# A change to a kernel

A Trainium2 kernel in raw Bass. Each change is traced through the code before it is run; then its result is given, and at the end why.

## The inputs

From the reference program:

~~~python
D_MODEL = 1024
BATCH = 1
SEQ = 512
DEPTH = 1
GRID_W = 64
CTX_LEN = 256
N_BRANCH = 4
MIX_WIDTH = D_MODEL // N_BRANCH
POOL_WINDOWS = (2, 4, 8, 16)
POOL_GROUPS = len(POOL_WINDOWS)
FNET_GROUPS = 4
HYENA_ORDER = 2
HYENA_BANDS = 16
HYENA_POS_DIM = 1 + 2 * HYENA_BANDS
HYENA_FILTER_HIDDEN = 64
HYENA_DECAY_TARGET = 1e-2
HYENA_FAST_DECAY = 0.3
HYENA_SLOW_DECAY = 1.5
HYENA_DECAY_SHIFT = 0.05
SHORT_CONV = 3
NA_HEAD_DIM = 64
NA_HEADS = MIX_WIDTH // NA_HEAD_DIM
NA_WIN_H = 8
NA_WIN_W = 16
FFN_HIDDEN = 2816
EPS = 1e-6
NEG_INF = -1e30
POOL_OFF = 0
FNET_OFF = POOL_OFF + MIX_WIDTH
HYENA_OFF = FNET_OFF + MIX_WIDTH
NA_OFF = HYENA_OFF + 3 * MIX_WIDTH
GATE_OFF = NA_OFF + 3 * MIX_WIDTH
IN_WIDTH = GATE_OFF + N_BRANCH * D_MODEL
N_MIXERS = 2
N_META = 16
FOX_HEADS = 16
FOX_HEAD_DIM = D_MODEL // FOX_HEADS
FOX_Q_BLOCK = 128
HGRN_EXPAND = 128
HGRN_HEADS = D_MODEL // HGRN_EXPAND
HGRN_DK = HGRN_EXPAND
HGRN_DV = D_MODEL // HGRN_HEADS
HGRN_CHUNK = 64
def setup_inputs(seed=0):
    out = dict(first_inputs(seed))
    for name, value in second_inputs(seed + 1).items():
        if name != "x":
            out[name + "_2"] = value
    return out
def setup_inputs(seed=0):
    import zlib
    import numpy as np
    out = dict(_drawn_inputs(seed))
    spreads = {}
    factors = {'ctx': 3.453,
     'b_mod': 4.329,
     'norm1_g': 8.0,
     'norm2_g': 7.646,
     'pool_scale': 8.0,
     'hyena_conv_b': 8.0,
     'hyena_filt_w1': 5.405,
     'hyena_filt_b1': 8.0,
     'hyena_filt_w2': 5.805,
     'hyena_filt_b2': 8.0,
     'hyena_filt_w3': 5.415,
     'hyena_filt_b3': 8.0,
     'hyena_freq': 8.0,
     'na_rpb': 8.0,
     'ffn_conv_b': 8.0,
     'attn_norm_2': 8.0,
     'ffn_norm_2': 3.906,
     'final_norm_2': 2.888,
     'fox_q_norm_2': 8.0,
     'fox_k_norm_2': 8.0}
    for name, (base, spread) in spreads.items():
        noise = np.random.default_rng([zlib.crc32(name.encode()), seed]).standard_normal(out[name].shape)
        drawn = base * np.exp(spread * noise) if base else spread * noise
        out[name] = jnp.asarray(drawn.astype(out[name].dtype))
    for name, factor in factors.items():
        out[name] = (out[name] * factor).astype(out[name].dtype)
    return out
~~~

## The kernel

This version passes the check below. Parts that the changes do not touch are left out, as marked.

~~~python
import math
import numpy as np
import concourse.bass as bass
from concourse import mybir
from concourse.alu_op_type import AluOpType as ALU
F32 = mybir.dt.float32
F32R = mybir.dt.float32r
ACT = mybir.ActivationFunctionType
AX = mybir.AxisListType
L = 512
NT = 528
D = 1024
# ... lines 13 to 24 left out
VOFF = {}
NV = 0
for _name, _n in VEC:
    VOFF[_name] = NV
# ... lines 29 to 34 left out
class Queue:
    def __init__(self, sem):
        self.sem, self.items, self.last = sem, [], None
    def put(self, fn, after=(), chain=True, sem=None, amount=1):
        waits = [t for t in after if t is not None]
        if chain and self.last is not None:
            waits.append(self.last)
        for t in waits:
            t.used = True
        tok = Tok(fn, waits, sem or self.sem, amount)
# ... lines 45 to 65 left out
def build(nc, A, out):
    U8 = 1024
    base = (nc.sbuf_base + 31) // 32 * 32
    def sbt(name, shape, dt, off):
        return nc.alloc_sbuf_tensor_at(name, shape, dt, offset=base + off)
    PS = nc.alloc_psum_tensor("PS", [128, 4096], F32)
    def bank(b, n=512, p0=0, p1=128, off=0):
        return PS[p0:p1, b * 512 + off:b * 512 + off + n]
    def sem(name):
        return nc.alloc_semaphore(name)
    PE, V, S, G, SP = (Queue(sem(n)) for n in ("s_pe", "s_dve", "s_act", "s_pool", "s_sp"))
    def mm(o, l, r, start, stop, after=()):
        NPE[0] += 2 if l.dtype == F32 else 1
        return PE.put(lambda e: e.matmul(o, l, r, start=start, stop=stop), after, chain=False)
    def tr(o, i, ident, after=()):
        NPE[0] += 1
        return PE.put(lambda e: e.transpose(o, i, ident), after, chain=False)
    def act(o, i, f, after=(), bias=None, scale=1.0, accum=None):
        kw = {} if bias is None else {"bias": bias}
        if accum is not None:
            kw["accum_out"] = accum
        return S.put(lambda e: e.activation(o, i, f, scale=scale, **kw), after)
    def tt(o, a, b, op, after=(), q=None):
        return (q or V).put(lambda e: e.tensor_tensor(o, a, b, op), after)
    def ts(o, a, s1, s2, op0, op1=None, after=(), q=None):
        if op1 is None:
            return (q or V).put(lambda e: e.tensor_scalar(o, a, s1, None, op0), after)
        return (q or V).put(lambda e: e.tensor_scalar(o, a, s1, s2, op0, op1), after)
    def stt(o, a, s, b, op0, op1, after=()):
        return V.put(lambda e: e.scalar_tensor_tensor(o, a, s, b, op0, op1), after)
    def cp(o, a, after=(), q=None):
        return (q or V).put(lambda e: e.tensor_copy(o, a), after)
    def rcp(o, a, after=()):
        return V.put(lambda e: e.reciprocal(o, a), after)
    def rmax(o, a, after=(), negate=False):
        return V.put(lambda e: e.tensor_reduce(o, a, AX.X, ALU.max, negate=negate), after)
    def memset(q, o, v, after=()):
        return q.put(lambda e: e.memset(o, v), after)
    nload = [0]
    def load(dst, src, after=(), q=None):
        nload[0] += 1
        s = sem(f"ld{nload[0]}")
        return (q or SP).put(lambda e: e.dma_start(dst, src), after, chain=False, sem=s, amount=16)
    VT = sbt("VT", [128, NV], F32, 0)
    ID = sbt("ID", [128, 128], F32, 1024 + 128)
    ONE = sbt("ONE", [128, 128], F32, 1664)
    MASK = sbt("MASK", [128, 128], F32, 2176)
    MODT = sbt("MODT", [128, 96], F32, 2688)
    SM = sbt("SM", [128, 256], F32, 3072)
    CACT = sbt("CACT", [128, 16], F32, 4096)
    CTMP = sbt("CTMP", [128, 16], F32, 4160)
    RST = sbt("RST", [128, 528], F32, 4224)
    FIX = 6400
    assert NV * 4 <= 1152
    WS = sbt("WS", [128, 3, 2048], F32, FIX)
    WH = sbt("WH", [128, 2, 2048], F32R, FIX + 24 * U8)
    WL = sbt("WL", [128, 2, 2048], F32R, FIX + 40 * U8)
    XO = FIX + 56 * U8
    XH = sbt("XH", [128, 8, NT], F32R, XO)
    XL = sbt("XL", [128, 8, NT], F32R, XO + 16896)
    SQ = sbt("SQ", [128, 8, NT], F32, XO + 16896)
    ZO = XO + 33792
    HH = sbt("HH", [128, 22, L], F32R, ZO)
    HL = sbt("HL", [128, 22, L], F32R, ZO + 45056)
    X = sbt("X", [128, 8, L], F32, ZO + 90112)
    TO = ZO + 90112 + 16384
    T = [sbt(f"T{i}", [128, L], F32, TO + 2048 * i) for i in range(3)]
    assert base + TO + 3 * 2048 <= nc.sbuf_usable_end, (base + TO + 6144, nc.sbuf_usable_end)
    def vec(name, i=0, p0=0, p1=128):
        c = VOFF[name] + i
        return VT[p0:p1, c:c + 1]
    A1, AC, A2, AF, QG, MOD1 = 0, 8, 16, 24, 32, 40
    t_vec = load(VT[:, :], A["vecs"])
    t_id = load(ID[:, :], A["ident"])
    t_mask = load(MASK[:, :], A["causal"])
    t_one = memset(G, ONE[:, :], 1.0)
    w_in = A["w_in"].rearrange("(k p) n -> p k n", p=128)
    w_mod = A["w_mod"].rearrange("(k p) n -> p k n", p=128)
# ... lines 144 to 149 left out
    u_in = A["ffn_w_in"].rearrange("(k p) n -> p k n", p=128)
    u_out = A["ffn_w_out"].rearrange("(k p) n -> p k n", p=128)
    chunks = []
    def cols(w, c, n, raw=False, k0=0, k1=8):
        chunks.append((raw, k1 - k0, n, [(0, w[:, k0:k1, c:c + n])]))
    for i in range(8):
# ... lines 156 to 166 stand in the diff
    for f in range(22):
        chunks.append((False, 8, 256, [(0, w_up[:, :, 128 * f:128 * f + 128]),
                                       (128, w_up[:, :, 2816 + 128 * f:2816 + 128 * f + 128])]))
    for m in range(8):
        for h in range(2):
            cols(w_dn, 128 * m, 128, k0=11 * h, k1=11 * h + 11)
    for i in range(16):
        cols(f_in, 256 * i, 256)
    cols(f_in, 4096, 16)
    for i in range(4):
        cols(f_out, 256 * i, 256)
    for f in range(22):
        chunks.append((False, 8, 256, [(0, u_in[:, :, 128 * f:128 * f + 128]),
                                       (128, u_in[:, :, 2816 + 128 * f:2816 + 128 * f + 128])]))
    for m in range(8):
        for h in range(2):
            cols(u_out, 128 * m, 128, k0=11 * h, k1=11 * h + 11)
    s_ws = [[sem(f"s_ws{i}_{j}") for j in range(2)] for i in range(3)]
    class Stream:
        def __init__(self):
            self.at = -1
# ... lines 188 to 190 left out
            self.left = {}
# ... lines 192 to 195 left out
        def loads(self):
            while self.loaded < len(chunks):
                j = self.loaded
                if j >= 3 and j - 3 not in self.left:
                    return
                raw, nk, n, parts = chunks[j]
                after = self.left[j - 3] if j >= 3 else []
                view = WS[:, j % 3, 0:nk * n].rearrange("p (k n) -> p k n", k=nk)
                toks = []
                for x, (c, src) in enumerate(parts):
                    w = src.shape[2]
                    dst = view[:, :, c:c + w]
                    toks.append(SP.put(lambda e, dst=dst, src=src: e.dma_start(dst, src), after, chain=False,
                                       sem=s_ws[j % 3][x], amount=16))
                self.landed[j] = toks
                self.loaded += 1
        def convert(self, j):
            raw, nk, n, parts = chunks[j]
            if raw or j in self.conv:
# ... lines 215 to 219 left out
            src = WS[:, j % 3, 0:size]
            h = act(WH[:, q % 2, 0:size], src, ACT.Copy, after=[*self.landed[j], old])
            lo = tt(WL[:, q % 2, 0:size], src, WH[:, q % 2, 0:size].bitcast(F32), ALU.subtract, after=[h, old])
            self.conv[j] = (h, lo, q)
            self.left[j] = [h, lo]
            self.nconv += 1
        def next(self):
# ... lines 227 to 233 stand in the diff
            self.loads()
            self.convert(j)
            if j + 1 < len(chunks):
                if j + 1 in self.landed:
                    self.convert(j + 1)
            self.loads()
            raw, nk, n, parts = chunks[j]
            if raw:
                v = WS[:, j % 3, 0:nk * n].rearrange("p (k n) -> p k n", k=nk)
                return v, None, self.landed[j]
            s = self.place[j]
            vh = WH[:, s, 0:nk * n].rearrange("p (k n) -> p k n", k=nk)
            vl = WL[:, s, 0:nk * n].rearrange("p (k n) -> p k n", k=nk)
# ... lines 247 to 252 stand in the diff
        free[b] = []
        return r
    def nextbank(banks=(0, 1, 2)):
        ring[0] += 1
        return banks[ring[0] % len(banks)]
    def prod(o, terms, after=(), first=True, last=True):
        n = len(terms)
        for i, (lh, ll, rh, rl) in enumerate(terms):
            t = mm(o, lh, rh, first and i == 0, False, after if i == 0 else ())
            t = mm(o, lh, rl, False, False)
            t = mm(o, ll, rh, False, last and i == n - 1)
        return t
    def prod32(o, terms, after=()):
        n = len(terms)
        for i, (l, r) in enumerate(terms):
            t = mm(o, l, r, i == 0, i == n - 1, after if i == 0 else ())
        return t
    def split(hi, lo, full, after=()):
# ... lines 271 to 301 stand in the diff
    cc0 = VOFF["cc"]
    s = act(CACT[:, :], VT[:, cc0:cc0 + 16], ACT.Silu, after=[t_vec])
    t_cact = s
    CA = CACT[:, :].rearrange("p (j k) -> p j k", j=2)
    MT = MODT[:, :].rearrange("p (m j) -> p m j", j=2)
    MODB = 7
    t_mod = {}
    def modchunk(i):
        w, _, ready = W.next()
        fr = take(MODB)
        for m in range(2):
            for k in range(8):
                t = mm(bank(MODB, 2, off=2 * (2 * i + m)), w[:, k, 128 * m:128 * m + 128], CA[:, :, k],
                       k == 0, k == 7, [*ready, t_cact, *fr] if k == 0 else ())
        for m in range(2):
            mb = 2 * i + m
            v = ts(MODT[:, 2 * mb:2 * mb + 2], bank(MODB, 2, off=2 * mb), vec("b_mod", mb), None, ALU.add,
# ... lines 319 to 324 stand in the diff
    KR = zone("KR", [128, 4, L], F32, 0)
    KI = zone("KI", [128, 4, L], F32, 8)
    FC = zone("FC", [128, 4, 1024], F32, 16)
    FH = zone("FH", [128, 4, 2, L], F32, 32)
    FP = zone("FP", [128, 4, L], F32, 48)
    FM = zone("FM", [128, 4, L], F32, 56)
# ... lines 331 to 336 left out
    FK = zone("FK", [64, L], F32, 77)
    FS1 = zone("FS1", [65, L], F32, 79)
    FAB = zone("FAB", [128, 2, L], F32, 81)
    FN = zone("FN", [128, 2, 256], F32, 85)
    l_ft = load(FT[:, :], A["feats"])
    l_w1 = load(FW1[:, :], A["filt_w1"])
# ... lines 343 to 350 stand in the diff
        ts(FK[:, :], FA[:, :], 1.0 / TWO_PI, MAGIC, ALU.mult, ALU.add)
        ts(FK[:, :], FK[:, :], -MAGIC, None, ALU.add)
        for c in (C1, C2, C3):
            stt(FA[:, :], FK[:, :], -c, FA[:, :], ALU.mult, ALU.add)
        c = ts(FA[:, :], FA[:, :], 3.1415925, -3.1415925, ALU.min, ALU.max)
# ... lines 356 to 366 stand in the diff
    for p in range(4):
        for o in range(2):
            b = nextbank()
            t = mm(bank(b), FS1[:, 128 * p:128 * p + 128], FW3[:, 512 * o:512 * o + 512], True, True,
                   [s2, one_row, l_w3, *take(b)])
            hv = FH[:, p, o, :]
            v = tt(hv.rearrange("p (d c) -> p d c", d=2), bank(b).rearrange("p (d c) -> p d c", d=2),
                   FD[:, p, :].unsqueeze(1).broadcast_to([128, 2, 256]), ALU.mult, after=[t, l_fd])
# ... lines 375 to 382 stand in the diff
        c = stt(FN[:, o, :], FN[:, o, :], EPS, bank(absb[o], 256, off=256), ALU.add, ALU.add)
        c = rcp(FN[:, o, :], FN[:, o, :])
        free[absb[o]] = [c]
    hm = {}
    for p in range(4):
        for o in range(2):
# ... lines 389 to 411 stand in the diff
        v = tt(SM[:, col:col + 8], SM[:, col:col + 8], VT[:, g1:g1 + 8], ALU.mult)
    t_a1 = v
    def scal(col):
        return lambda k: SM[:, col + k:col + k + 1]
    def vecs(name):
        return lambda k: vec(name, k)
    def modcol(part, j=0):
# ... lines 419 to 430 stand in the diff
    def terms_t(w, wl, tok, XX=(XH, XL)):
        return [(XX[0][:, k, tok[0]:tok[1]], XX[1][:, k, tok[0]:tok[1]], w[:, k, :], wl[:, k, :])
                for k in range(8)]
    def flat(x):
        return [t for y in x for t in y]
# ... lines 436 to 438 left out
    PU = zone("PU", [128, 2, NT], F32, 47.75)
    FU = zone("FU", [128, 2, L], F32, 43.75)
    HV = zone("HV", [128, 6, L], F32, 52)
    Q1 = zone("Q1", [128, 2, L], F32, 64)
    K1 = zone("K1", [128, 2, L], F32, 68)
# ... lines 444 to 451 stand in the diff
        stt(dst[:, 1:L], src[:, 0:L - 1], w[0], dst[:, 1:L], ALU.mult, ALU.add, [a])
        return stt(dst[:, 0:L - 1], src[:, 1:L], w[2], dst[:, 0:L - 1], ALU.mult, ALU.add)
    pj = {}
# ... lines 455 to 463 stand in the diff
                    pj["fnet", m] = v = act(FU[:, m, :], bank(b), ACT.Copy, [t, t_z])
                elif i < 5:
                    c = 2 * (i - 2) + m
                    pj["hy", c] = v = conv3(HV[:, c, :], bank(b), [vec("conv_w", 6 * x + c) for x in range(3)],
                                            vec("conv_b", c), [t, t_fpe])
                elif i == 5:
                    pj["q", m] = v = act(Q1[:, m, :], bank(b), ACT.Copy, [t], scale=0.125)
                else:
                    pj["k", m] = v = act(K1[:, m, :], bank(b), ACT.Copy, [t])
                free[b] = [v]
            if i == 6:
                for m in range(2):
                    b = nextbank()
                    t = prod(bank(b, 256), terms(w, wl, 128 * m, tok=(0, 256), XX=(HCH, HCL)),
                             [*ready, *flat(cn), *take(b)])
                    pj["kc", m] = v = act(KC[:, m, :], bank(b, 256), ACT.Copy, [t])
                    free[b] = [v]
        else:
            for c in range(4):
                b = nextbank()
                t = prod(bank(b, 256), terms_t(w, wl, (128 * c, 128 * c + 128)), [*ready, *take(b)])
                pj["v", c] = v = act(V1[:, c, :], bank(b, 256), ACT.Copy, [t])
                free[b] = [v]
            for c in range(2):
                b = nextbank()
# ... lines 489 to 500 stand in the diff
    CLS = zone("CLS", [128, 4, 1024], F32, 24)
    CC = zone("CC", [128, 256], F32, 110.25)
    AB = zone("AB", [128, 4, 2, 256], F32, 88)
    l_cls = load(CLS[:, :, :], A["four_l"].rearrange("(k p) n -> p k n", p=128), [t_pe_proj], G)
    l_cc = load(CC[:, :], A["four_c"], [t_pe_proj], G)
    ab = {}
    for tb in range(4):
        b = nextbank()
        fr = take(b)
        for fb in range(2):
            t = mm(bank(b, 256, off=256 * fb), FU[:, fb, 128 * tb:128 * tb + 128], CC[:, :], True, True,
                   [l_cc, pj["fnet", 0], pj["fnet", 1], *fr])
        ab[tb] = v = cp(AB[:, tb, :, :].rearrange("p f n -> p (f n)"), bank(b), [t, pj["fnet", 1]])
        free[b] = [v]
    ysplit = {}
    for fb in range(2):
        b = nextbank()
        t = prod32(bank(b), [(AB[:, tb, fb, 128 * x:128 * x + 128], CLS[:, tb, 512 * x:512 * x + 512])
                             for tb in range(4) for x in range(2)], [l_cls, ab[3], *take(b)])
        v = cp(T[0][:, :], bank(b), [t])
        free[b] = [v]
# ... lines 522 to 530 left out
    P2 = zone("P2", [128, 2, NT], F32, 24)
    P4 = zone("P4", [128, 2, NT], F32, 28.5)
    P8 = zone("P8", [128, NT], F32, 33)
# ... lines 534 to 536 left out
    l_cnt = load(CNT[:, :, :], A["inv_cnt"], [t_pe_proj], G)
    l_pw = load(PW[:, :, :], A["pool_wd"], [t_pe_proj], G)
    for m in range(2):
        v = tt(P2[:, m, 1:528], PU[:, m, 0:527], PU[:, m, 1:528], ALU.add, [pj["pool", 0], pj["pool", 1], t_fn, m2])
    for m in range(2):
        tt(P4[:, m, 2:527], P2[:, m, 1:526], P2[:, m, 3:528], ALU.add)
    tt(P8[:, 4:525], P4[:, 1, 2:523], P4[:, 1, 6:527], ALU.add)
    tt(PR[64:128, 1, :], P8[64:128, 4:516], P8[64:128, 12:524], ALU.add)
# ... lines 545 to 553 left out
        free[b] = [c]
# ... lines 555 to 658 left out
    def na_scores(n):
# ... lines 660 to 663 left out
        fr = [*take(b), *take(b + 1), pj["q", h // 2], pj["k", h // 2], pj["kc", h // 2]]
        mm(bank(b), q, K1[a0:a1, h // 2, :], True, True, fr)
        return mm(bank(b + 1, 256), q, KC[a0:a1, h // 2, :], True, True)
    def na_soften(n, t):
# ... lines 668 to 672 left out
        v = tt(tile[:, 0:512], bank(b), BM[:, h, s0:s0 + 512], ALU.add, [t, t_bm, old, t_hs[0]])
        c = cp(tile[:, 512:768], bank(b + 1, 256))
        free[b] = [c]
        free[b + 1] = [c]
        return softmax(tile, 768, AT[:, n % 4, :], None, [])
    def na_pt(n, p):
        fr = [*take(2), *take(3), p]
        for c in range(6):
            t = tr(PS[:, 1024 + 128 * c:1152 + 128 * c], NTP[n % 3][:, 128 * c:128 * c + 128], ID[:, :], fr)
        pe_tr[n] = t
        s = act(NPT[n % 2][:, :, :].rearrange("p c q -> p (c q)"), PS[:, 1024:1792], ACT.Copy,
                [t, pv_last.get(n - 2)])
        free[2] = free[3] = [s]
        return s
    def na_values(n, ready):
# ... lines 688 to 690 left out
        fr = [ready, *take(b), *[pj["v", c] for c in range(4)], pj["vc", 1]]
        for c in range(6):
            v = V1[:, c, 64 * h:64 * h + 64] if c < 4 else VC[:, c - 4, 64 * h:64 * h + 64]
            t = mm(PS[a0:a1, 512 * b + 128 * i:512 * b + 128 * i + 128], v, NPT[n % 2][:, c, :], c == 0, c == 5,
                   fr if c == 0 else ())
        pv_last[n] = t
    def na_finish(n):
# ... lines 698 to 700 left out
        c = act(T[m][:, :], bank(6 + m), ACT.Copy, [pv_last[n], *t_hs])
        free[6 + m] = [c]
        split(YH[:, 6 + m, :], YL[:, 6 + m, :], T[m][:, :], [c])
    attention(16, na_scores, na_soften, None, na_pt, na_values, na_finish)
    t_y = [S.last, V.last]
    t_na_pe = PE.last
    mark("gates and branches")
    GT = [zone("GT0", [128, 8, L], F32, 0), zone("GT1", [128, 8, L], F32, 48)]
    MGH = zone("MGH", [128, 8, L], F32R, 16)
# ... lines 710 to 716 stand in the diff
        for b4 in range(4):
            w, wl, ready = W.next()
            for m in range(2):
                b = nextbank(allb)
# ... lines 721 to 726 stand in the diff
                b = nextbank(allb)
                t = prod(bank(b), [(w[:, 2 * b4 + x, 128 * m:128 * m + 128], wl[:, 2 * b4 + x, 128 * m:128 * m + 128],
                                    YH[:, 2 * b4 + x, :], YL[:, 2 * b4 + x, :]) for x in range(2)],
                         [*ready, *t_y, *take(b)])
                gg = g[:, 2 * b4 + m, :]
                v = tt(gg if b4 else T[m][:, :], gg, bank(b), ALU.mult, [t, tg[b4, m], *mg[-2:]])
                free[b] = [v]
                if b4:
# ... lines 735 to 740 stand in the diff
    x1 = []
    for i in range(4):
        w, wl, ready = W.next()
        for m in range(2):
            b = nextbank(allb)
            k = 2 * i + m
            t = prod(bank(b), terms(w, wl, 128 * m, XX=(MGH, MGL)), [*ready, *mg, *take(b)])
            v = stt(X[:, k, :], bank(b), modcol(2)(k), X[:, k, :], ALU.mult, ALU.add, [t, l_x2])
            free[b] = [v]
# ... lines 750 to 766 stand in the diff
                          vec("fconv_b", f), [ts_[1], *out[-4:]])
                s = act(f1, T[0][:, :], ACT.Silu, [c, *out[-4:]])
                v = tt(f1, f1, bank(bs[0]), ALU.mult, [s, ts_[0]])
                free[bs[1]] = [c]
                free[bs[0]] = [v]
            else:
                s = act(f1, bank(bs[0]), ACT.Silu, [ts_[0], *out[-4:]])
                v = tt(f1, f1, bank(bs[1]), ALU.mult, [s, ts_[1]])
                free[bs[0]] = [s]
                free[bs[1]] = [v]
            out += split(HH[:, f, :], HL[:, f, :], f1, [v])
        return out
    def ffn_down(hid, gate, after):
        res = []
        for k in range(8):
            b = nextbank(allb)
            fr = take(b)
            for h in range(2):
                w, wl, ready = W.next()
                t = prod(bank(b), terms(w, wl, 0, XX=(HH, HL), nk=11, k0=11 * h), [*ready, *hid, *fr],
                         first=h == 0, last=h == 1)
            if gate is None:
                v = tt(X[:, k, :], X[:, k, :], bank(b), ALU.add, [t])
            else:
                v = stt(X[:, k, :], bank(b), gate(k), X[:, k, :], ALU.mult, ALU.add, [t])
            free[b] = [v]
            res.append([v])
        return res
    META = sbt("META", [128, 8, 16], F32, ZO + 110 * U8 + 256)
    l_meta = load(META[:, :, :], A["metaT"].rearrange("(k p) n -> p k n", p=128), [t_bm], G)
    mark("up1")
# ... lines 798 to 808 stand in the diff
    VF = zone("VF", [128, 5, 1024], F32, 32.5)
    FG = zone("FG", [128, 8, L], F32, 52.5)
    NCK = [zone(f"NCK{i}", [128, NT], F32, 68.5 + 2.125 * i) for i in range(2)]
    FTP = [zone(f"FTP{i}", [128, NT], F32, 72.75 + 2.125 * i) for i in range(3)]
    FPT = [zone(f"FPT{i}", [128, 5, 128], F32, 79.25 + 2.5 * i) for i in range(2)]
    CT = zone("CT", [16, NT], F32, 84.25)
# ... lines 815 to 817 left out
    FB = zone("FB", [16, NT], F32, 79.25)
    FE = zone("FE", [16, NT], F32, 81.5)
    FO = zone("FO", [16, NT], F32, 72.75)
    KQ = zone("KQ", [16, NT], F32, 74.875)
    BT = sbt("BT", [128, 4, 4], F32, ZO + 110 * U8 + 768)
    t_dn = PE.last
    l_e16 = load(E16[:, :, :], A["e16"], [t_dn], G)
    l_e2 = load(E2[:, :, :], A["e2"], [t_dn], G)
    qg = ts(SM[:, QG:QG + 1], vec("q_g"), 0.125, None, ALU.mult)
    fox_k = {}
    SQQ = [FTP[2], zone("SQQ1", [128, NT], F32, 81.75)]
    def headnorm(dst, w0, n, sums, gain, last, ncol):
        s = act(KQ[:, 0:ncol], sums, ACT.Sqrt, [last, t_eps], bias=SM[0:16, 255:256], scale=1.0 / 64)
        r = rcp(KQ[:, 0:ncol], KQ[:, 0:ncol], [s])
        for m in range(8):
            if ncol == L:
                b = nextbank((0, 1, 2))
                o = bank(b)
                fr = take(b)
                t = mm(o, E2[:, m, :], KQ[:, 0:L], True, True, [r, l_e2, *fr])
            else:
                b = 3 if m % 2 else 1
                fr = [*take(b), *take(b + 1)]
                o = PS[:, 512 * b + 496:512 * b + 1024]
                mm(PS[:, 512 * b + 496:512 * b + 512], E2[:, m, :], KQ[:, 0:16], True, True, [r, l_e2, *fr])
                t = mm(bank(b + 1), E2[:, m, :], KQ[:, 16:NT], True, True)
            v = stt(dst[:, m, :], dst[:, m, :], gain, o, ALU.mult, ALU.mult, [t])
            if ncol == L:
                free[b] = [v]
            else:
                free[b] = free[b + 1] = [v]
        return v
    sq_free = [None, None]
    for i in range(4):
# ... lines 852 to 859 stand in the diff
            tq = sq_free[m] = mm(bank(7, p1=16), E16[:, mb, :], SQQ[m][:, 0:L], mb == 0, mb == 7,
                                 [s, l_e16, *take(7)])
    tqn = headnorm(QT, 0, L, bank(7, p1=16), SM[:, QG:QG + 1], tq, L)
    free[7] = [tqn]
    for i in range(4):
        w, wl, ready = W.next()
        for m in range(2):
            mb = 2 * i + m
            b = 3 if m % 2 else 1
            fr = [*take(b), *take(b + 1)]
            t = prod(PS[:, 512 * b + 496:512 * b + 512], terms(w, wl, 128 * m, tok=(0, 16)), [*ready, *flat(meta), *fr])
            t = prod(bank(b + 1), terms(w, wl, 128 * m, tok=(16, NT)))
            full = PS[:, 512 * b + 496:512 * b + 1024]
            c = act(KT[:, mb, :], full, ACT.Copy, [t, t_dn])
            s = act(SQQ[m][:, :], full, ACT.Square, [t, sq_free[m]])
            free[b] = free[b + 1] = [s]
            fr = [*take(6), *take(7)] if mb == 0 else []
            mm(PS[0:16, 512 * 6 + 496:512 * 7], E16[:, mb, :], SQQ[m][:, 0:16], mb == 0, mb == 7, [s, *fr])
            tk = sq_free[m] = mm(bank(7, p1=16), E16[:, mb, :], SQQ[m][:, 16:NT], mb == 0, mb == 7)
    tkn = headnorm(KT, 0, NT, PS[0:16, 512 * 6 + 496:512 * 8], vec("k_g"), tk, NT)
    free[6] = free[7] = [tkn]
    mark("fox v,g,f")
    tv = []
    for i in range(4):
        w, wl, ready = W.next()
        for c in range(5):
            n = 128 if c < 4 else 16
            b = nextbank((0, 1, 2, 3))
            t = prod(bank(b, 256, p1=n), terms_t(w, wl, (128 * c, 128 * c + n)), [*ready, *take(b)])
            tv.append(act(VF[0:n, c, 256 * i:256 * i + 256], bank(b, 256, p1=n), ACT.Copy, [t]))
            free[b] = [tv[-1]]
    tgt = []
    for i in range(4):
        w, wl, ready = W.next()
        for m in range(2):
            b = nextbank((0, 1, 2, 3))
            t = prod(bank(b), terms(w, wl, 128 * m, tok=(16, NT)), [*ready, *take(b)])
            s = act(FG[:, 2 * i + m, :], bank(b), ACT.Sigmoid, [t])
            free[b] = [s]
            tgt.append(s)
    w, wl, ready = W.next()
    fr = [*take(4), *take(5)]
    t = prod(PS[0:16, 512 * 4 + 496:512 * 5], terms(w, wl, 0, n=16, tok=(0, 16)), [*ready, *fr])
    t = prod(bank(5, p1=16), terms(w, wl, 0, n=16, tok=(16, NT)))
    ffull = PS[0:16, 512 * 4 + 496:512 * 6]
    v = ts(FB[:, :], ffull, vec("fox_b", 0, 0, 16), None, ALU.add, after=[t])
    free[4] = free[5] = [v]
# ... lines 907 to 912 left out
    fr = take(0)
# ... lines 914 to 916 left out
    free[0] = [t_cq]
# ... lines 918 to 927 left out
        fr = [*take(0), *take(1)]
# ... lines 929 to 931 left out
        free[0] = free[1] = [s]
# ... lines 933 to 941 left out
        fr = [*take(b), *take(b + 1), tqn, tkn]
        mm(PS[:, 512 * b + 496:512 * b + 512], q, KT[a0:a1, h // 2, 0:16], True, True, fr)
        return mm(bank(b + 1, w), q, KT[a0:a1, h // 2, 16:16 + w], True, True)
    def fx_soften(n, t):
# ... lines 946 to 950 left out
        free[2] = free[3] = [v]
        if i == 3:
            prev_h[h] = v
        v = tt(tile[:, w - 128:w], tile[:, w - 128:w], MASK[:, :], ALU.add, [t_mask])
        return softmax(tile, w, BT[:, n % 4, :], None, [])
    def fx_pt(n, p):
        h, i = units[n]
        fr = [*take(4), *take(5), p]
        for c in range(i + 1):
            t = tr(bank(4, 128, off=128 * c), FTP[n % 3][:, 128 * c:128 * c + 128], ID[:, :], fr)
        w = 128 * (i + 1)
        t = tr(bank(5, 128, p1=16), FTP[n % 3][:, w:w + 16], ID[:, :], fr)
        pe_tr[n] = t
        old = pv_last.get(n - 2)
        act(FPT[n % 2][:, 0:i + 1, :].rearrange("p c q -> p (c q)"), bank(4, w), ACT.Copy, [t, old])
        s = act(FPT[n % 2][0:16, 4, :], bank(5, 128, p1=16), ACT.Copy, [t, old])
        free[4] = free[5] = [s]
        return s
    def fx_values(n, ready):
# ... lines 970 to 972 left out
        fr = [ready, *take(b), *tv]
        o = PS[a0:a1, 512 * b + 128 * i:512 * b + 128 * i + 128]
        for c in range(i + 1):
            mm(o, VF[:, c, 64 * h:64 * h + 64], FPT[n % 2][:, c, :], c == 0, False, fr if c == 0 else ())
        pv_last[n] = mm(o, VF[0:16, i + 1, 64 * h:64 * h + 64], FPT[n % 2][0:16, 4, :], False, True)
    t_xo = []
    def fx_finish(n):
# ... lines 980 to 983 left out
        v = tt(T[m % 2][:, :], bank(6 + m % 2), FG[:, m, :], ALU.mult, [pv_last[n], tgt[m], *t_xo[-4:]])
        free[6 + m % 2] = [v]
        t_xo.extend(split(XH[:, m, 16:NT], XL[:, m, 16:NT], T[m % 2][:, :], [v, t_last_proj]))
    attention(64, fx_scores, fx_soften, None, fx_pt, fx_values, fx_finish)
    mark("fox out")
    x3 = []
    for i in range(4):
        w, wl, ready = W.next()
        for m in range(2):
            b = nextbank(allb)
            k = 2 * i + m
            t = prod(bank(b), terms(w, wl, 128 * m, tok=(16, NT)), [*ready, *t_xo, *take(b)])
            v = tt(X[:, k, :], X[:, k, :], bank(b), ALU.add, [t])
            free[b] = [v]
# ... lines 998 to 1011 stand in the diff
    totals = {}
    queues = (PE, V, S, G, SP)
    for t in outs:
        t.used = True
    for q in queues:
        q.count(totals)
    end = [(t.sem, t.value) for t in outs]
    with nc.Block() as block:
        @block.tensor
        def _(e):
            PE.emit(e)
        @block.vector
        def _(e):
            V.emit(e)
        @block.scalar
        def _(e):
            S.emit(e)
        @block.gpsimd
        def _(e):
            G.emit(e)
        @block.sync
        def _(e):
# ... lines 1034 to 1036 left out
def constants():
# ... lines 1038 to 1041 left out
    dft = np.concatenate([np.cos(ang), np.sin(ang)], 1)
# ... lines 1043 to 1058 left out
    tt = np.arange(L)
    inv = np.zeros((128, 2, L))
    for g, win in enumerate((2, 4, 8, 16)):
        lo = np.clip(tt - win // 2, 0, L)
        hi = np.clip(tt - win // 2 + win, 0, L)
        inv[64 * (g % 2):64 * (g % 2) + 64, g // 2, :] = 1.0 / (hi - lo)
    col = np.arange(64)
    c0 = np.clip(col - 8, 0, 48)
# ... lines 1067 to 1083 left out
def pack(x):
    A = {}
    vecs = np.zeros((128, NV), np.float32)
    def put(name, a):
        vecs[:a.shape[0], VOFF[name]:VOFF[name] + a.shape[1]] = a
    def cols(a):
        return a.reshape(-1, 128).T
# ... lines 1091 to 1152 left out
~~~

## The check

Each version is built for the chip and then run in the instruction-level simulator with its race detector on. The run must end, and the outputs must be finite and agree with the reference within bounds. A version can fail by a data race, a semaphore race, a deadlock, NaN or inf, wrong values, a read of memory that it has not written, or a refusal by the build. The simulator fills memory that was never written with NaN and refuses most reads of bytes that still belong to an earlier tile. The race detector takes semaphore waits and drains, with what follows from them, as order. Queue order serves between TensorE's matmuls and transposes, except in the row-tile case below; on another engine it does not order a compute instruction's write after an earlier compute instruction's read, whatever the distance. It also counts as data races, when nothing orders them, two engines on one PSUM bank and 32-partition quadrant, reads included; two matmuls from different row tiles of one tiling mode into one bank and quadrant; and two Pool instructions in which different Q7 cores both read or both write the same 16 partitions, the cores being counted from each operand's start partition. A wait on an engine's compute instruction covers its earlier compute instructions. Most reads of SBUF or PSUM bytes last written under another tensor's name are refused, padding included.

## Change 1, to the kernel above

~~~diff
--- before.py
+++ after.py
@@ -156,11 +156,10 @@
         cols(w_mod, 256 * i, 256, raw=True)
     for i in range(8):
         cols(w_in, 256 * i, 256)
-        cols(w_mod, 256 * (8 + 2 * i), 256, raw=True)
-        cols(w_mod, 256 * (9 + 2 * i), 256, raw=True)
     for dd in range(4):
         for b in range(4):
             cols(w_in, 2048 + b * 1024 + dd * 256, 256)
+            cols(w_mod, 256 * (8 + 4 * dd + b), 256, raw=True)
         cols(w_br, dd * 256, 256)
     for i in range(4):
         cols(w_out, 256 * i, 256)
@@ -227,7 +226,7 @@
             if self.at >= 0:
                 if self.at in self.conv:
                     self.done[self.conv[self.at][2]] = PE.last
-                else:
+                elif self.at not in self.left:
                     self.left[self.at] = [PE.last]
             self.at += 1
             j = self.at
@@ -247,6 +246,7 @@
             return vh, vl, [self.conv[j][0], self.conv[j][1]]
     W = Stream()
     free = {b: [] for b in range(8)}
+    t_rst = [None]
     ring = [0]
     def take(b):
         r = free[b]
@@ -271,31 +271,62 @@
         h = act(hi, full, ACT.Copy, after=after)
         l = tt(lo, full, hi.bitcast(F32), ALU.subtract, after=[h, *after])
         return [h, l]
-    def rms(src, n, c0, scales, shifts, dst, sq, after, ready=(), full=False):
-        b = nextbank()
-        fr = take(b)
+    def rms_stats(sq, after, src, n, c0, stat, ready=()):
+        blocks = [(x, min(128, n - x)) for x in range(0, n, 128)]
+        nb, w = len(blocks), blocks[0][1]
+        fr = [t for i in range(nb) for t in take(3 + i)]
         for k in range(8):
             s = act(sq[:, k, c0:c0 + n], src(k), ACT.Square, after=[*after[k], *(ready if k == 0 else ())])
-            t = mm(bank(b, n), ONE[:, :], sq[:, k, c0:c0 + n], k == 0, k == 7, [s, t_one, *fr])
-        s = act(RST[:, 0:n], bank(b, n), ACT.Sqrt, after=[t, t_eps], bias=SM[:, 255:256], scale=1.0 / D)
-        free[b] = [s]
-        r = rcp(RST[:, 0:n], RST[:, 0:n], after=[s])
+            for i, (x, w) in enumerate(blocks):
+                t = mm(bank(3 + i, 1, p1=w), sq[:, k, c0 + x:c0 + x + w], ONE[:, 0:1], k == 0, k == 7,
+                       [s, t_one, *fr] if i == 0 else ())
+        sums = PS[0:w, 1536:1536 + 512 * nb].rearrange("p (i c) -> p i c", c=512)[:, :, 0]
+        s = act(stat[0:w, 0:nb], sums, ACT.Sqrt, after=[t, t_eps], bias=SM[0:w, 255:256], scale=1.0 / D)
+        for i in range(nb):
+            free[3 + i] = [s]
+        r = rcp(stat[0:w, 0:nb], stat[0:w, 0:nb], after=[s])
+        b = 3
+        fr = take(b)
+        for i, (x, w) in enumerate(blocks):
+            v = ts(RST[0:w, x:x + w], ID[0:w, 0:w], stat[0:w, i:i + 1], None, ALU.mult, after=[t_id, t_rst[0]])
+            t = mm(bank(b, w, off=x), ONE[0:w, :], RST[0:w, x:x + w], True, True, [v, *fr])
+        t_rst[0] = t
+        return b, t
+    def rms_apply(st, src, n, c0, scales, shifts, dst, sq, ready=(), full=False):
+        b, t = st
         toks = []
+        late = None
         for k in range(8):
-            cell = sq[:, k, c0:c0 + n]
-            x = tt(cell, src(k), RST[:, 0:n], ALU.mult, after=[r, t])
+            cell = dst(k) if full else sq[:, k, c0:c0 + n]
+            v = stt(cell, src(k), scales(k), bank(b, n), ALU.mult, ALU.mult, after=[t, *ready])
             if full:
-                toks.append([act(dst(k), cell, ACT.Copy, after=[x, *ready], scale=scales(k))])
+                toks.append([v])
                 continue
-            if shifts is not None:
-                f = act(cell, cell, ACT.Identity, after=[x, *ready], bias=shifts(k), scale=scales(k))
+            hi, lo = dst(k)
+            if shifts is None:
+                h = act(hi, cell, ACT.Copy, after=[v, *ready])
+                now = lambda hi=hi, lo=lo, h=h, cell=cell: toks.append(
+                    [h, tt(lo, cell, hi.bitcast(F32), ALU.subtract, after=[h])])
             else:
-                f = act(cell, cell, ACT.Copy, after=[x, *ready], scale=scales(k))
-            hi, lo = dst(k)
-            h = act(hi, cell, ACT.Copy, after=[f])
-            l = tt(lo, cell, hi.bitcast(F32), ALU.subtract, after=[h])
-            toks.append([h, l])
+                h = act(hi, cell, ACT.Identity, after=[v, *ready], bias=shifts(k))
+                now = lambda hi=hi, lo=lo, h=h, cell=cell, k=k: toks.append(
+                    [h, stt(lo, cell, shifts(k), hi.bitcast(F32), ALU.add, ALU.subtract, after=[h])])
+            if late:
+                late()
+            late = now
+        free[b] = [v]
+        if late:
+            late()
         return toks
+    def prodk(outs, terms_of, after, ready_k):
+        for k in range(8):
+            for x, o in enumerate(outs):
+                lh, ll, rh, rl = terms_of[x][k]
+                w = [*after, *ready_k[k]] if x == 0 else ()
+                mm(o, lh, rh, k == 0, False, w)
+                mm(o, lh, rl, False, False)
+                t = mm(o, ll, rh, False, k == 7)
+        return t
     t_eps = memset(G, SM[:, 255:256], EPS)
     def mark(name):
         PHASES.append((name, NPE[0]))
@@ -319,6 +350,26 @@
                    after=[t, t_vec])
             t_mod[mb] = v
         free[MODB] = [v]
+    MACC = sbt("MACC", [128, 256], F32, ZO + 111 * U8)
+    def modchunk_v(i):
+        w, _, ready = W.next()
+        for k in range(8):
+            if k == 0:
+                v = ts(MACC[:, :], w[:, k, :], CACT[:, k:k + 1], None, ALU.mult, after=[*ready, t_cact, *t_macc])
+            else:
+                v = stt(MACC[:, :], w[:, k, :], CACT[:, k:k + 1], MACC[:, :], ALU.mult, ALU.add)
+        W.left[W.at] = [v]
+        def rest():
+            fr = take(MODB)
+            for m in range(2):
+                t = mm(bank(MODB, 1, off=m), MACC[:, 128 * m:128 * m + 128], ONE[:, 0:1], True, True, [v, *fr])
+            t_macc[:] = [t]
+            o = MODT[:, 4 * i:4 * i + 4].rearrange("p (m j) -> p m j", j=2)[:, :, 0]
+            u = tt(o, bank(MODB, 2), VT[:, 2 * i:2 * i + 2], ALU.add, after=[t])
+            free[MODB] = [u]
+            t_mod[2 * i] = t_mod[2 * i + 1] = u
+        return rest
+    t_macc = []
     mark("hyena filters")
     def zone(name, shape, dt, k):
         return sbt(name, shape, dt, ZO + int(k * U8))
@@ -343,8 +394,10 @@
     l_w2 = load(FW2[:, :], A["filt_w2"])
     l_w3 = load(FW3[:, :], A["filt_w3"])
     l_fd = load(FD[:, :, :], A["decay"].rearrange("(k p) n -> p k n", p=128))
-    l_fc = load(FC[:, :, :], A["dft"].rearrange("(k p) n -> p k n", p=128))
     W.loads()
+    xsrc = A["xT"].rearrange("(k p) n -> p k n", p=128)
+    l_x = load(X[:, :, :], xsrc, q=S)
+    l_fc = load(FC[:, :, :], A["dft"].rearrange("(k p) n -> p k n", p=128), q=S)
     def sine(o, pre, bname, after, busy=()):
         a = ts(FA[:, :], pre, vec(bname, 0, 0, 64), vec("f_freq", 0, 0, 64), ALU.add, ALU.mult,
                after=[*after, *busy, t_vec])
@@ -356,11 +409,18 @@
         s = act(o, FA[:, :], ACT.Sin, after=[c])
         return a, s
     one_row = memset(G, FS1[64:65, :], 1.0)
+    modchunk(0)
     t = mm(bank(3, p1=64), FW1[:, :], FT[:, :], True, True, [l_ft, l_w1])
     _, s1 = sine(FS1[0:64, :], bank(3, p1=64), "f_b1", [t])
+    modchunk(1)
+    modchunk(2)
+    xk = lambda k: X[:, k, :]
     t = mm(bank(4, p1=64), FW2[:, :], FS1[0:64, :], True, True, [s1, l_w2])
     _, s2 = sine(FS1[0:64, :], bank(4, p1=64), "f_b2", [t], [s1])
     free[3] = free[4] = [s2]
+    modchunk(3)
+    ST = SM[:, 240:252]
+    xst = rms_stats(SQ, [[l_x]] * 8, xk, L, 0, ST)
     absb = [5, 6]
     tabs = [None, None]
     hs = {}
@@ -375,8 +435,9 @@
             free[b] = [v]
             i = (2 * p + o) % 2
             s = act(FAB[:, i, :], hv, ACT.Abs, after=[v, tabs[i]])
-            tabs[i] = mm(bank(absb[o]), ONE[:, :], FAB[:, i, :], p == 0, p == 3, [s, t_one])
+            tabs[i] = mm(bank(absb[o]), ONE[:, :], FAB[:, i, :], p == 0, p == 3, [s, t_one, *take(absb[o])])
             hs[p, o] = v
+        modchunk(4 + p)
     z0 = memset(V, FH[0:1, 0, :, 256:512], 0.0, after=[s])
     for o in range(2):
         c = cp(FN[:, o, :], bank(absb[o], 256), after=tabs)
@@ -389,23 +450,8 @@
             hf, hb = FH[:, p, o, 0:256], FH[:, p, o, 256:512]
             tt(FP[:, p, 256 * o:256 * o + 256], hf, hb, ALU.add)
             hm[p] = tt(FM[:, p, 256 * o:256 * o + 256], hf, hb, ALU.subtract)
-    FNF = FN[:, :, :].rearrange("p o c -> p (o c)")
-    for j in range(4):
-        for kind, (src, dst) in enumerate(((FP, KR), (FM, KI))):
-            b = nextbank()
-            t = prod32(bank(b), [(FC[:, s_, 512 * kind + 128 * j:512 * kind + 128 * j + 128], src[:, s_, :])
-                                 for s_ in range(4)], [l_fc, hm[3], *take(b)])
-            v = stt(dst[:, j, :], bank(b), 1.0 / 512.0, FNF, ALU.mult, ALU.mult, after=[t])
-            free[b] = [v]
-    t_filter = v
-    t_fpe = t
     mark("modulation of the first norm")
     CTX = zone("CTX", [128, 8, 256], F32, 16)
-    l_ctx = load(CTX[:, :, :], A["ctxT"].rearrange("(k p) n -> p k n", p=128), after=[t_fpe], q=G)
-    xsrc = A["xT"].rearrange("(k p) n -> p k n", p=128)
-    l_x = load(X[:, :, :], xsrc)
-    for i in range(8):
-        modchunk(i)
     g1 = VOFF["norm1_g"]
     for j, col in ((0, A1), (1, AC)):
         v = ts(SM[:, col:col + 8], MT[:, 8:16, j], 1.0, None, ALU.add)
@@ -419,12 +465,25 @@
         return lambda k: MT[:, 8 * part + k, j:j + 1]
     def xdst(c0, n):
         return lambda k: (XH[:, k, c0:c0 + n], XL[:, k, c0:c0 + n])
-    xn = rms(lambda k: X[:, k, :], L, 0, scal(A1), modcol(0), xdst(0, L), SQ, [[l_x]] * 8, [t_a1])
+    xn = rms_apply(xst, xk, L, 0, scal(A1), modcol(0), xdst(0, L), SQ, [t_a1])
+    FNF = FN[:, :, :].rearrange("p o c -> p (o c)")
+    for j in range(4):
+        for kind, (src, dst) in enumerate(((FP, KR), (FM, KI))):
+            b = nextbank((0, 1, 2))
+            t = prod32(bank(b), [(FC[:, s_, 512 * kind + 128 * j:512 * kind + 128 * j + 128], src[:, s_, :])
+                                 for s_ in range(4)], [l_fc, hm[3], *take(b)])
+            v = stt(dst[:, j, :], bank(b), 1.0 / 512.0, FNF, ALU.mult, ALU.mult, after=[t])
+            free[b] = [v]
+    t_filter = v
+    t_fpe = t
+    l_ctx = load(CTX[:, :, :], A["ctxT"].rearrange("(k p) n -> p k n", p=128), after=[t_fpe], q=G)
     HCH = zone("HCH", [128, 8, 256], F32R, 24)
     HCL = zone("HCL", [128, 8, 256], F32R, 32)
     SQC = zone("SQC", [128, 8, 256], F32, 40)
-    cn = rms(lambda k: CTX[:, k, :], 256, 0, scal(AC), modcol(0, 1), lambda k: (HCH[:, k, :], HCL[:, k, :]),
-             SQC, [[l_ctx]] * 8, [t_a1, t_fpe])
+    def ctxnorm():
+        st = rms_stats(SQC, [[l_ctx]] * 8, lambda k: CTX[:, k, :], 256, 0, ST, [t_fpe])
+        return rms_apply(st, lambda k: CTX[:, k, :], 256, 0, scal(AC), modcol(0, 1),
+                         lambda k: (HCH[:, k, :], HCL[:, k, :]), SQC, [t_a1, t_fpe])
     def terms(w, wl, c, n=128, tok=(0, L), XX=(XH, XL), nk=8, k0=0):
         return [(w[:, k, c:c + n], wl[:, k, c:c + n], XX[0][:, k0 + k, tok[0]:tok[1]],
                  XX[1][:, k0 + k, tok[0]:tok[1]]) for k in range(nk)]
@@ -444,8 +503,7 @@
     V1 = zone("V1", [128, 4, 256], F32, 20)
     KC = zone("KC", [128, 2, 256], F32, 16)
     VC = zone("VC", [128, 2, 256], F32, 18)
-    t_z = cn[-1][-1]
-    m1 = memset(G, PU[:, :, 0:8], 0.0, [t_filter, t_fpe, t_z])
+    m1 = memset(G, PU[:, :, 0:8], 0.0, [t_filter, t_fpe])
     m2 = memset(G, PU[:, :, 520:528], 0.0)
     def conv3(dst, src, w, bias, after):
         a = act(dst, src, ACT.Identity, after=after, bias=bias, scale=w[1])
@@ -455,9 +513,16 @@
     for i in range(8):
         w, wl, ready = W.next()
         if i < 7:
+            if i == 0:
+                bb = [nextbank(), nextbank()]
+                tf = prodk([bank(b) for b in bb], [terms(w, wl, 128 * m) for m in range(2)],
+                           [*ready, *take(bb[0]), *take(bb[1])], xn)
             for m in range(2):
-                b = nextbank()
-                t = prod(bank(b), terms(w, wl, 128 * m), [*ready, *flat(xn), *take(b)])
+                if i == 0:
+                    b, t = bb[m], tf
+                else:
+                    b = nextbank()
+                    t = prod(bank(b), terms(w, wl, 128 * m), [*ready, *flat(xn), *take(b)])
                 if i == 0:
                     pj["pool", m] = v = cp(PU[:, m, 8:520], bank(b), [t, m2])
                 elif i == 1:
@@ -489,12 +554,10 @@
                 t = prod(bank(b, 256), terms_t(w, wl, (128 * c, 128 * c + 128), XX=(HCH, HCL)), [*take(b)])
                 pj["vc", c] = v = act(VC[:, c, :], bank(b, 256), ACT.Copy, [t])
                 free[b] = [v]
-        modchunk(8 + 2 * i)
-        modchunk(9 + 2 * i)
+        if i == 0:
+            cn = ctxnorm()
+            t_z = cn[-1][-1]
     t_pe_proj = PE.last
-    g2 = VOFF["norm2_g"]
-    v = ts(SM[:, A2:A2 + 8], MT[:, 32:40, 0], 1.0, None, ALU.add)
-    t_a2 = tt(SM[:, A2:A2 + 8], SM[:, A2:A2 + 8], VT[:, g2:g2 + 8], ALU.mult)
     def half(m):
         return 64 * (m % 2), 64 * (m % 2) + 64
     mark("fourier mixer")
@@ -710,7 +773,8 @@
     MGL = zone("MGL", [128, 8, L], F32R, 32)
     gt_free = [[t_na_pe, *t_y], [t_na_pe, *t_y]]
     mg = []
-    allb = (0, 1, 2, 3, 4, 5, 6)
+    later = []
+    allb = (0, 1, 2)
     for dd in range(4):
         g = GT[dd % 2]
         tg = {}
@@ -721,6 +785,9 @@
                 t = prod(bank(b), terms(w, wl, 128 * m), [*ready, *take(b)])
                 tg[b4, m] = s = act(g[:, 2 * b4 + m, :], bank(b), ACT.Sigmoid, [t, *gt_free[dd % 2]])
                 free[b] = [s]
+                if later:
+                    later.pop()()
+            later.append(modchunk_v(8 + 4 * dd + b4))
         w, wl, ready = W.next()
         for m in range(2):
             for b4 in range(4):
@@ -735,6 +802,10 @@
                     v = tt(T[m][:, :], T[m][:, :], gg, ALU.add)
             mg += split(MGH[:, 2 * dd + m, :], MGL[:, 2 * dd + m, :], T[m][:, :], [v, t_na_pe])
         gt_free[dd % 2] = [v]
+    later.pop()()
+    g2 = VOFF["norm2_g"]
+    v = ts(SM[:, A2:A2 + 8], MT[:, 32:40, 0], 1.0, None, ALU.add)
+    t_a2 = tt(SM[:, A2:A2 + 8], SM[:, A2:A2 + 8], VT[:, g2:g2 + 8], ALU.mult)
     t_br = PE.last
     l_x2 = load(X[:, :, :], xsrc, [t_br], G)
     mark("output projection, residual")
@@ -750,17 +821,18 @@
             x1.append([v])
     t_xfree = PE.last
     mark("norm2")
-    xk = lambda k: X[:, k, :]
-    xn = rms(xk, L, 0, scal(A2), modcol(3), xdst(0, L), SQ, x1, [t_xfree, t_a2])
+    xn = rms_apply(rms_stats(SQ, x1, xk, L, 0, ST, [t_xfree]), xk, L, 0, scal(A2), modcol(3), xdst(0, L), SQ, [t_a2])
     def ffn_up(xn, c0, conv):
         out = []
         for f in range(22):
             w, wl, ready = W.next()
             bs = [nextbank(allb), nextbank(allb)]
             ts_ = []
-            for m in range(2):
-                ts_.append(prod(bank(bs[m]), terms(w, wl, 128 * m, tok=(c0, c0 + L)),
-                                [*ready, *flat(xn), *take(bs[m])]))
+            tm = [terms(w, wl, 128 * m, tok=(c0, c0 + L)) for m in range(2)]
+            if f == 0:
+                ts_ = [prodk([bank(b) for b in bs], tm, [*ready, *take(bs[0]), *take(bs[1])], xn)] * 2
+            for m in range(2 if f else 0):
+                ts_.append(prod(bank(bs[m]), tm[m], [*ready, *flat(xn), *take(bs[m])]))
             f1 = T[1 + f % 2][:, :]
             if conv:
                 c = conv3(T[0][:, :], bank(bs[1]), [vec("fconv_w", 22 * x + f) for x in range(3)],
@@ -798,11 +870,13 @@
     hid = ffn_up(xn, 0, True)
     t_upe = PE.last
     mark("down1")
+    mk = lambda k: META[:, k, :]
+    meta = rms_apply(rms_stats(SQ, [[l_meta]] * 8, mk, 16, 0, ST, [t_upe]), mk, 16, 0, vecs("attn_g"), None,
+                     xdst(0, 16), SQ)
     x2 = ffn_down(hid, modcol(5), [])
     mark("norms3")
-    meta = rms(lambda k: META[:, k, :], 16, 0, vecs("attn_g"), None, xdst(0, 16), SQ, [[l_meta]] * 8, [t_upe])
-    h1 = rms(xk, L, 16, vecs("final_g"), None, lambda k: X[:, k, :], SQ, x2, [t_upe], full=True)
-    xn = rms(xk, L, 16, vecs("attn_g"), None, xdst(16, L), SQ, h1)
+    h1 = rms_apply(rms_stats(SQ, x2, xk, L, 16, ST, [t_upe]), xk, L, 16, vecs("final_g"), None, xk, SQ, full=True)
+    xn = rms_apply(rms_stats(SQ, h1, xk, L, 16, ST), xk, L, 16, vecs("attn_g"), None, xdst(16, L), SQ)
     mark("forgetting attention")
     QT = zone("QT", [128, 8, L], F32, 0)
     KT = zone("KT", [128, 8, NT], F32, 16)
@@ -852,8 +926,15 @@
         w, wl, ready = W.next()
         for m in range(2):
             mb = 2 * i + m
-            b = nextbank((0, 1, 2))
-            t = prod(bank(b), terms(w, wl, 128 * m, tok=(16, NT)), [*ready, *flat(xn), *take(b)])
+            if mb == 0:
+                bb = [nextbank((0, 1, 2)), nextbank((0, 1, 2))]
+                tf = prodk([bank(b) for b in bb], [terms(w, wl, 128 * x, tok=(16, NT)) for x in range(2)],
+                           [*ready, *take(bb[0]), *take(bb[1])], xn)
+            if i == 0:
+                b, t = bb[m], tf
+            else:
+                b = nextbank((0, 1, 2))
+                t = prod(bank(b), terms(w, wl, 128 * m, tok=(16, NT)), [*ready, *flat(xn), *take(b)])
             c = act(QT[:, mb, :], bank(b), ACT.Copy, [t, t_dn])
             s = act(SQQ[m][:, 0:L], bank(b), ACT.Square, [t, sq_free[m]])
             free[b] = [s]
@@ -998,14 +1079,14 @@
             x3.append([v])
     t_fo = PE.last
     mark("norm4")
-    xn = rms(xk, L, 16, vecs("ffn_g"), None, xdst(16, L), SQ, x3, [t_fo])
+    xn = rms_apply(rms_stats(SQ, x3, xk, L, 16, ST, [t_fo]), xk, L, 16, vecs("ffn_g"), None, xdst(16, L), SQ)
     mark("up2")
     hid = ffn_up(xn, 16, False)
     t_up2 = PE.last
     mark("down2")
     x4 = ffn_down(hid, None, [])
     mark("norm5")
-    y = rms(xk, L, 16, vecs("final2_g"), None, lambda k: X[:, k, :], SQ, x4, [t_up2], full=True)
+    y = rms_apply(rms_stats(SQ, x4, xk, L, 16, ST, [t_up2]), xk, L, 16, vecs("final2_g"), None, xk, SQ, full=True)
     outs = []
     for k in range(8):
         outs.append(load(out[128 * k:128 * k + 128, :], X[:, k, :], y[k]))
~~~

### Trace

1. The diff, hunk by hunk.
 - Chunk list: raw `w_mod` chunks 8 to 23 move from the `w_in` loop into the gate loop.
 - `Stream.next`: `left` is kept where already set.
 - `t_rst` is added.
 - `rms` becomes `rms_stats` (banks 3 to 6, `ST`, `RST`, `ID`) and `rms_apply` (bank 3). `prodk` is added.
 - `MACC` is added at `ZO + 111 * U8`, with `modchunk_v` (bank 7).
 - X and dft loads move to the ScalarE queue.
 - `modchunk(0..7)` and x's statistics move into the filter phase, and `take(absb[o])` is added.
 - Filter products and the ctx load come after the first apply. The ctx norm becomes `ctxnorm()`.
 - `m1` loses its wait on `t_z`. Projection 0 uses `prodk`, and `ctxnorm()` runs at the end of i = 0.
 - Gates: `allb` becomes three banks, with deferred `later`.
 - norm2, `ffn_up`, meta, fox, norm4 and norm5 use the new helpers. The meta norm moves before `ffn_down`.

2. Is the chunk order still the consumption order? List: raw 0 to 7, eight `w_in`, then for each dd four times (gate, raw 8+4dd+b), then `w_br`. Consumption: `modchunk(0)`, (1), (2), (3), then `modchunk(4 + p)` for p = 0..3, eight projections, then gate and `modchunk_v(8 + 4 * dd + b4)`. For dd = 3, b4 = 3 the raw index is 23 on both sides. It matches.

3. Slot release for `modchunk_v`: `W.left[W.at] = [v]`, where v is the last VectorE read (k = 7). VectorE puts are chained, so v covers k = 0..6. The load three chunks on waits for v, and the new `elif self.at not in self.left` keeps it. The slot semaphore has been waited through `ready` before v. Closed.

4. `rms_stats` for n = 512: blocks (0,128) to (384,128). Each matmul has a [128,128] stationary operand and `ONE[:, 0:1]`, and writes one column of bank 3+i. The start at k = 0 touches only its own bank, so four open groups do not clear each other's bits. `sums` picks columns 0, 512, 1024 and 1536, giving [128,4]. For n = 16, w = 16 and nb = 1. The diagonal product with `ONE[0:w, :]` broadcasts stat[n] to all partitions. Its starts in one bank hit disjoint columns that never accumulate further, which the Trainium skill's "PSUM — Partial Sum Buffer" allows, since a start clears bits and not data.

5. Could `stat` or `RST` be overwritten while still read? The Sqrt waits for t. The first matmul waits for `free[3]`, mostly the previous apply's last VectorE op on bank 3, and chaining puts the diagonal `ts` before that op. `RST` writes wait for `t_rst[0]`. Both hold.

6. Does anyone take bank 3 between `xst` and its apply? Filters use `nextbank()` = (0, 1, 2), the sums use 5 and 6 with `take(absb[o])`, and modulation uses 7. No one does. The apply's `stt` has one PSUM tensor input, which is legal.

7. SQ and XL share bytes. Cell k is written as SQ, read by `hi` and by the `lo` op, and `lo` overwrites only cell k. Deferring `lo` by one k leaves other cells alone. For meta, columns 0:16 are written after `t_upe`, and the later norms start at 16. Closed.

8. `modchunk_v` operands: `MACC` holds sums over k of weight times `CACT[:, k]`, the j = 0 half. The ones product sums partitions into bank 7, columns 0 and 1. The j = 1 values for later parts are not read: `modcol(0, 1)` and `MT[:, 8:16, j]` stay inside chunks 0 to 7. The bias is `VT[:, 2 * i:2 * i + 2]`, right only if `VOFF["b_mod"]` is 0, and the `VEC` lines are left out. `rest()` is popped before the next `modchunk_v`, so `t_macc` guards `MACC`.

9. Space: `MACC` ends at 6400 + 57344 + 33792 + 112·1024 = 212224 bytes above base. The passing `CC` ends at 6400 + 57344 + 33792 + 113920 = 211456. The growth over `CC` is 768 bytes, while 208 KiB is 212992. The value of `nc.sbuf_base` is not printed, so this stays open but small. `CC` and `MACC` share 256 bytes; `CC` is read only in the Fourier phase, long before VectorE's chain reaches `MACC`.

10. The moved context norm. `SQC = zone("SQC", [128, 8, 256], F32, 40)` covers bytes 40960 to 49152 of the zone. `PU = zone("PU", [128, 2, NT], F32, 47.75)` starts at 48896. They overlap in 256 bytes: `SQC[:, 7, 192:256]` is `PU[:, 0, 0:64]`. In the old code the context norm was finished first, `m1` waited for `t_z`, and the PU copies waited for `m2`. Does anything replace that order?

11. Walk i = 0. The GpSimd `m1` memset writes `PU[:, :, 0:8]` after `[t_filter, t_fpe]`. `prodk` runs, then `cp(PU[:, m, 8:520], bank(b), [t, m2])` on VectorE writes columns 8 to 519. Only then is `cn = ctxnorm()` traced. Its ScalarE squares `act(sq[:, k, ...], src(k), ACT.Square, ...)` wait for `l_ctx`, for `t_fpe` at k = 0, and for the previous ScalarE op.

12. Is the k = 7 square ordered with the PU copy by another route? `l_ctx` is a DMA after `t_fpe` alone, unchained on the GpSimd queue ahead of `m1`. Earlier ScalarE ops wait for the norm's VectorE `v` and for converts. The converts traced so far, those of projection chunks 0 and 1, wait for their loads and for PE marks before the projection product. The `lo` subtracts sit on VectorE before `cp`. The bank tokens in `fr` go only to the statistics matmuls. So the square never waits for `cp` or for `m1`, and neither waits for the square. ScalarE writes `SQC[:, 7, 192:256]` while VectorE writes `PU[:, 0, 8:64]` and GpSimd `PU[:, 0, 0:8]`, with no order. The Trainium skill's "Architecture — The Big Picture" calls unsynchronised concurrent access by independent engines a real hazard.

13. Follow-on damage. The apply's `stt` into `SQC[:, 7, :]` is chained on VectorE after `cp`, so it certainly replaces PU's first 64 columns. The pool mixer's `tt(P2[:, m, 1:528], PU[:, m, 0:527], ...)` then reads bytes last written under SQC. That is a refused read on every schedule, but much later. A nearer one is possible: if `cp` lands after the square, the k = 7 statistics matmul reads PU's bytes as SQC.

14. FU (43.75 to 47.75) also overlaps SQC, but its copy at i = 1 keeps `t_z`, now from the finished `ctxnorm()`. KC, VC and V1 lie over CTX and are written on ScalarE at i = 6 and 7; the ctx projection at i = 6 waits for `flat(cn)`. HCH and HCL come after `t_fpe`. Those close.

15. Remaining spots: `ffn_up` and fox `prodk` wait per k on `xn[k]`, and the last product covers both banks. In fox, `bb[1]` is released only at m = 1. Banks 0 to 2 suffice for the pairs in `ffn_up`, as both are freed each trip. Nothing further.

16. Weighing: the PU and SQC overlap has no order between ScalarE and either VectorE or GpSimd on any schedule, and it is met in the first projection. The stale read of PU follows in the pool mixer, with a smaller chance that a refused SQC read is reported first. The `b_mod` offset and the space sum rest on unseen lines and do not decide. The forecast is a data race between the context norm's squares and the writes of PU.

Verdict before the run: it fails with a data race (chance of passing: 3 in 100).

### Result

The version failed with a data race.

~~~text
RaceCondition: Single-core race (core 0)
WRITE(SQC_90) without proper synchronization with prior op WRITE(PU_93) which is Pool instruction #9, but this WRITE is only synchronized with Pool instructions through #7.
Prior Instruction I-14521 :  PL Memset wait:S[ld11]>=16 out=[dt.float32@PU_93_set:[[1056, 128], [528, 2], [1, 8]]] mode=Const constant=0  update:S[s_pool]++1
Current Instruction I-12264 : ACT Activation wait:S[s_act]>=37 out=[dt.float32@SQC_90_set+1792:[[2048, 128], [1, 256]]] in=[dt.float32@CTX_87_set+1792:[[2048, 128], [1, 256]], 0, 1, 0] func=ActivationFunctionType.Square  update:S[s_act]++1
~~~

## Trying a fix

Steps 10 to 12 found it: I-12264 is the k = 7 square (`SQC_90_set+1792`, ScalarE), I-14521 the `m1` memset of `PU_93` (Pool #9, synchronized through #7). A repair must separate the 256 shared bytes; ending `SQC` at 47.75 does so and keeps `ctxnorm()` late.

~~~diff
--- before.py
+++ after.py
@@ -480,5 +480,5 @@
     HCH = zone("HCH", [128, 8, 256], F32R, 24)
     HCL = zone("HCL", [128, 8, 256], F32R, 32)
-    SQC = zone("SQC", [128, 8, 256], F32, 40)
+    SQC = zone("SQC", [128, 8, 256], F32, 39.75)
     def ctxnorm():
         st = rms_stats(SQC, [[l_ctx]] * 8, lambda k: CTX[:, k, :], 256, 0, ST, [t_fpe])
~~~

`SQC` then spans 39.75 to 47.75 and `PU` starts at 47.75, so race and stale `PU` read both go. The new overlap is `SQC[:, 0, 0:64]` with `HCL[:, 7, 192:256]`. Only the last `lo` writes that part of `HCL`, after `h` of k = 7 and every earlier VectorE step, hence after all uses of cell 0. `FU` still waits for `t_z`. The unseen `b_mod` offset and later phases remain the risk; a pass is likelier than not. Chance of passing: 77 in 100.

The patched version passed the check.

The pass confirms that disjoint bytes end the race; that the new overlap with `HCL` is ordered rests on the code and this run, and the patched version was not run on a chip. The patch cures the fault and gives up nothing of the change. "must separate" is too strong: order would also do, with `ctxnorm()` between `prodk` and the `PU` copies and `m1` after `t_z`, at the cost of holding back those writes.

## Why change 1 failed

The rule, from the message, is that two engines' writes to the same bytes need an order. Before the change `m1`'s wait on `t_z` gave it, and the `PU` copies followed through `m2`. The change drops that wait and calls `ctxnorm()` after the `PU` writes.

A chip would be harmed (not run): by the code, the chained `stt` into `SQC[:, 7, :]` follows `cp` on VectorE and overwrites `PU` columns that the pool mixer reads.

The trace in hindsight. The forecast was right, with the right cause. Step 10 found the 256-byte overlap, and steps 11 and 12 decided it by showing that neither `m1` nor `cp` is ordered with the square. The message names the `m1` pair. The `cp` pair of step 12 is likely a race as well, but it is not named. In step 5, "the previous apply's last VectorE op" does not fit norm2, because `na_pt` has taken bank 3 in between and set `free[2] = free[3] = [s]`; its conclusion still holds there, because the squares wait for `x1`, which comes after the old reads of `stat` on VectorE's chain.

The later fault of step 13, the pool mixer reading bytes last written as `SQC`, is absent from the patched version because `SQC` and `PU` no longer overlap. Its pass also bears out the code at step 8's doubt about the `b_mod` offset and at step 9's about space, since it keeps `MACC` and `modchunk_v`. Both doubts rested on left-out or unprinted values.

To carry over. When a block that uses scratch at a fixed offset is moved past later writes, or a wait on its result is dropped, compare the byte range of its scratch with every tile whose writes may have lost their order with it; each overlap needs another order or other bytes. Here the dropped wait on `t_z` had kept `m1` safe over a 256-byte overlap, and `cp` was safe because it waited for `m2` and the context norm stood before it on VectorE's chain.
